# A change to a kernel

A Trainium2 kernel in Tile. Each change is traced through the code before it is run; then its result is given, and at the end why.

## The inputs

From the reference program:

~~~python
D_MODEL = 1024
BATCH = 1
SEQ = 256
DEPTH = 2
N_MIXERS = 2
N_HEADS = 8
HEAD_DIM = D_MODEL // N_HEADS
DIFF_HALF = HEAD_DIM // 2
MOBA_BLOCK = 256
MOBA_TOPK = 3
Q_BLOCK = 128
D_FF = -(-8 * D_MODEL // (3 * 256)) * 256
N_BUCKETS = 32
MAX_EXACT = N_BUCKETS // 2
MAX_DISTANCE = 2048
N_MOBA_LAYERS = (DEPTH + 1) // 2
N_DIFF_LAYERS = DEPTH // 2
RMS_EPS = 1e-6
NEG_INF = -1e30
DEPTH_2 = 1
D_MIX = D_MODEL
D_POOL = D_MIX // 2
D_LRU = D_MIX - D_POOL
POOL_WINDOWS = (2, 4, 8, 16)
N_POOL_GROUPS = len(POOL_WINDOWS)
POOL_GROUP_WIDTH = D_POOL // N_POOL_GROUPS
LRU_HEADS = 8
LRU_BLOCK = D_LRU // LRU_HEADS
CONV_WIDTH = 4
LRU_C = 8.0
D_FF_2 = 4 * D_MODEL
PLE_DIM = 256
D_IN_PROJ = D_POOL + D_LRU + D_LRU
_drawn_inputs = setup_inputs
def setup_inputs(seed=0):
    out = dict(first_inputs(seed))
    for name, value in second_inputs(seed + 1).items():
        if name != "x":
            out[name + "_2"] = value
    return out
def setup_inputs(seed=0):
    import zlib
    import numpy as np
    out = dict(_drawn_inputs(seed))
    spreads = {}
    factors = {'pool_b_2': 8.0,
     'pool_scale_2': 3.873,
     'conv_b_2': 8.0,
     'gate_a_b_2': 64.0,
     'gate_x_b_2': 64.0,
     'norm_ple_g_2': 36.693,
     'b_ple_gate_2': 200.0}
    for name, (base, spread) in spreads.items():
        noise = np.random.default_rng([zlib.crc32(name.encode()), seed]).standard_normal(out[name].shape)
        drawn = base * np.exp(spread * noise) if base else spread * noise
        out[name] = __import__('jax').numpy.asarray(drawn.astype(out[name].dtype))
    for name, factor in factors.items():
        out[name] = (out[name] * factor).astype(out[name].dtype)
    return out
~~~

## The kernel

This version passes the check below. Parts that the changes do not touch are left out, as marked.

~~~python
import math
from contextlib import ExitStack
import concourse.bass as bass
import concourse.tile as tile
from concourse import mybir
from concourse._compat import with_exitstack
from concourse.masks import make_identity
F32 = mybir.dt.float32
F32R = mybir.dt.float32r
AF = mybir.ActivationFunctionType
ALU = mybir.AluOpType
AX = mybir.AxisListType
P = 128
D = 1024
NH = 8
DFF = 2816
DFF2 = 4096
EPS = 1e-6
LAM0 = 0.8 - 0.6 * math.exp(-0.3)
NEG = -1e30
LAG = 8
NSP = 10
NRAW = 3
NMOD = 5
def c_act(n):
    return 0.08 + 0.833e-3 * n
def c_dve(n):
    return 0.1 + 1.04e-3 * n
def c_dve2(n):
    return 0.1 + 0.52e-3 * n
LAT = {"P": 0.2, "A": 0.15, "V": 0.15, "G": 0.15, "D": 0.0}
MARGIN = 0.2
class Ev:
    __slots__ = ("t",)
    def __init__(self):
        self.t = None
class Slot:
    __slots__ = ("tile", "t", "ring")
    def __init__(self, tile, ring):
        self.tile, self.t, self.ring = tile, 0.0, ring
    def release(self, t):
        self.t = max(self.t, t)
        self.ring.free.append(self)
class Ring:
    def __init__(self, tiles):
        self.free = [Slot(x, self) for x in tiles]
    def take(self):
        if not self.free:
            return None
        s = min(self.free, key=lambda z: z.t)
        self.free.remove(s)
        return s
class Sched:
    def __init__(self):
        self.clk = {k: 0.0 for k in "PAVGD"}
        self.th = []
        self.seq = 0
    def spawn(self, gen):
        self.seq += 1
        t = [gen, self.seq, None, None]
        self.th.append(t)
        self.advance(t, None)
    def advance(self, t, val):
        try:
            t[2] = t[0].send(val)
        except StopIteration:
            t[2] = None
            self.th.remove(t)
    def run(self):
        while self.th:
            moved = False
            for t in list(self.th):
                r = t[2]
                if r is None:
                    continue
                if r[0] == "ev":
                    if r[1].t is not None:
                        self.advance(t, r[1].t)
                        moved = True
                elif r[0] == "acq":
                    s = r[1].take()
                    if s is not None:
                        self.advance(t, s)
                        moved = True
            if moved:
                continue
            best = None
            for t in self.th:
                r = t[2]
                if r[0] != "E":
                    continue
                _, eng, dur, ready, pen, gate = r
                if callable(pen):
                    pen = pen()
                if gate is not None and not gate():
                    continue
                start = max(self.clk[eng], ready)
                key = (start + pen, pen, t[1])
                if best is None or key < best[0]:
                    best = (key, t, start)
            if best is None:
                raise RuntimeError(f"stuck: {[(x[0].__name__, x[2]) for x in self.th]}")
            _, t, start = best
            eng, dur = t[2][1], t[2][2]
            self.clk[eng] = start + dur
            self.advance(t, start + dur + LAT[eng])
def PE(dur, ready=0.0, pen=-0.3, gate=None):
    return ("E", "P", dur, ready + MARGIN, pen, gate)
def ACT(n, ready=0.0, pen=0.0):
    return ("E", "A", c_act(n), ready, pen, None)
def DVE(n, ready=0.0, pen=0.0):
    return ("E", "V", c_dve(n), ready, pen, None)
def DVE2(n, ready=0.0, pen=0.0):
    return ("E", "V", c_dve2(n), ready, pen, None)
def POOL(dur, ready=0.0):
    return ("E", "G", dur, ready, 0.0, None)
def prio(gen, pen):
    val = None
    while True:
        try:
            r = gen.send(val)
        except StopIteration as e:
            return e.value
        if r[0] == "E" and r[1] in "AV":
            r = r[:4] + (r[4] + pen, r[5])
        val = yield r
def EV(e):
    return ("ev", e)
def ACQ(r):
    return ("acq", r)
@with_exitstack
def model_kernel(ctx: ExitStack, tc: tile.TileContext, a: dict, out: bass.AP):
    nc = tc.nc
    S = Sched()
    V, A, G, T, SP = nc.vector, nc.scalar, nc.gpsimd, nc.tensor, nc.sync
    sb = ctx.enter_context(tc.tile_pool(name="sb", bufs=1))
    ps = ctx.enter_context(tc.tile_pool(name="ps", bufs=1, space=bass.MemoryType.PSUM))
    dr = ctx.enter_context(tc.tile_pool(name="dr", bufs=1, space=bass.MemoryType.DRAM))
    def mk(name, n, dt=F32, rows=P):
        return sb.tile([rows, n] if isinstance(n, int) else [rows, *n], dt, name=name, tag=name)
    sp_ring = Ring([mk(f"sp{i}", (2, 1024), F32R) for i in range(NSP)])
    raw_ring = Ring([mk(f"raw{i}", 2048) for i in range(NRAW)])
    mod_ring = Ring([mk(f"mod{i}", 1024) for i in range(NMOD)])
    acc_ring = Ring([mk(f"acc{i}", 1024) for i in range(2)])
    X = [[mk(f"x{b}{h}", 512) for h in range(2)] for b in range(2)]
    XS = [[mk(f"xs{b}{i}", (2, 4, P), F32R) for i in range(3)] for b in range(2)]
    kT = mk("kT", 2048)
    BI = mk("bi", 2048)
    raw_ext = Ring([kT, BI])
    VV = [[mk(f"v{b}{h}", 512) for h in range(2)] for b in range(2)]
    acc_q = Ring([VV[0][i // 2][:, (i % 2) * 256:(i % 2) * 256 + 256] for i in range(4)])
    QT = [mk(f"qT{b}", 1024) for b in range(2)]
    hn_ring = [Ring([mk(f"hn{b}{i}", 512) for i in range(2)]) for b in range(2)]
    e_ring = [Ring([mk(f"e{b}{i}", 512) for i in range(2)]) for b in range(2)]
    pt_ring = [Ring([mk(f"pt{b}{i}", 256) for i in range(4)]) for b in range(2)]
    st_ring = [Ring([mk(f"st{b}{i}", 8) for i in range(6)]) for b in range(2)]
    A_ring = [Ring([ps.tile([P, 512], F32, name=f"A{b}{i}", tag=f"A{b}{i}") for i in range(2)]) for b in range(2)]
    U_ring = [Ring([ps.tile([P, 512], F32, name=f"U{b}", tag=f"U{b}")]) for b in range(2)]
    t_ring = Ring([ps.tile([P, 512], F32, name=f"t{i}", tag=f"t{i}") for i in range(2)])
    ident = mk("ident", P)
    ones = mk("ones", P, F32R)
    nhalf = mk("nhalf", 4)
    cT = mk("cT", 8)
    cols = mk("cols", 64)
    junk = mk("junk", 512, mybir.dt.bfloat16)
    lamc = mk("lamc", 1)
    ls4 = mk("ls4", 4)
    hlast = mk("hlast", 4)
    stream = []
    units = []
    stage = [0]
    def add_w(kind, dst, srcs):
        u = []
        for i in range(2):
            q = {"kind": kind, "ev": Ev(), "uses": 2, "slot": None, "stage": stage[0]}
            units.append(q)
            u.append(q)
        stream.append({"t": "w", "dst": dst, "srcs": srcs, "u": u, "ev": Ev()})
    def w_U(w, c0):
        for h in range(2):
            w_Uh(w, c0, h)
    def w_UG(w, j):
        v = w.rearrange("(k p) (g n) -> p k g n", p=P, g=2)
        for h in range(2):
            def dst(r):
                z = r.rearrange("p (k g n) -> p k g n", k=4, g=2)
                return [z[:, :, 0], z[:, :, 1]]
            add_w("U", dst, [v[:, 4 * h:4 * h + 4, g, 256 * j:256 * j + 256] for g in range(2)])
    def w_D(w, k0):
        v = w.rearrange("(k p) n -> p k n", p=P)
        add_w("D", lambda r: [r.rearrange("p (k n) -> p k n", k=2)], [v[:, k0:k0 + 2, :]])
    mods = {}
    def add_mod(name, row, uses=2):
        m = {"t": "mod", "row": row, "raw": Ev(), "ev": [Ev() for _ in range(4)], "uses": uses, "slot": None, "plain": True}
        mods[name] = m
        if row is not None:
            stream.append(m)
        return m
    SEC = {"sh_a": 0, "s_a": 1, "gg_a": 2, "sh_f": 3, "s_f": 4, "gg_f": 5}
    NG = {"s_a": 0, "gg_a": 1, "s_f": 2, "gg_f": 3}
    def ada(layer, sec, width=1024, pe=(0, 0, 0, 0)):
        m = {"t": "mod", "row": a["norm_g"][layer, NG[sec]] if sec in NG else None, "raw": Ev(),
             "ev": [Ev() for _ in range(4)], "uses": 2, "slot": None, "plain": False}
        mods[f"{sec}{layer}"] = m
        w = a["ada_w"][layer].rearrange("(k p) n -> p k n", p=P)
        nk = 2048 // width
        res = [m]
        for c0 in range(0, 1024, width):
            col = SEC[sec] * 1024 + c0
            accum = {"slot": None, "ev": Ev()}
            for k in range(0, 8, nk):
                res.append({"t": "ada", "sec": sec, "m": m, "k": k, "nk": nk, "c0": c0, "w": width,
                            "src": w[:, k:k + nk, col:col + width], "brow": a["ada_b"][layer, col:col + width],
                            "acc": accum, "ev": Ev(), "pe": pe[c0 // 256]})
        return res
    def weave(ws, extra):
        base = len(stream)
        for f in ws:
            f()
        own = stream[base:]
        del stream[base:]
        n, k, done = len(own), len(extra), 0
        for i, e in enumerate(own):
            while done < k and done * n < (i + 1) * k - 0 and done < round((i + 1) * k / n):
                stream.append(extra[done])
                done += 1
            stream.append(e)
        stream.extend(extra[done:])
    FIRST = [(0, 0), (1, 0), (0, 1), (1, 1), (2, 0), (2, 1), (0, 2), (1, 2), (0, 3), (1, 3), (2, 2), (2, 3)]
    def w_QK(w, i):
        v = w.rearrange("(k p) n -> p k n", p=P)
        def dst(r):
            z = r.rearrange("p (c k n) -> p c k n", c=2, k=2)
            return [z[:, 0], z[:, 1]]
        add_w("U", dst, [v[:, 2 * i:2 * i + 2, c0:c0 + 512] for c0 in (0, 1024)])
    def w_Uh(w, c0, h):
        v = w.rearrange("(k p) n -> p k n", p=P)
        add_w("U", lambda r: [r.rearrange("p (k n) -> p k n", k=4)], [v[:, 4 * h:4 * h + 4, c0:c0 + 512]])
    def qkv(w):
        return [lambda c=c: w_U(w, c) for c in (0, 1024, 2048, 512, 1536, 2560)]
    def wo(w):
        return [lambda k=k: w_D(w, k) for k in (0, 2, 4, 6)]
    def ffn_w(w1, w2):
        fs = []
        for j in range(12):
            if j < 11:
                fs.append(lambda j=j: w_UG(w1, j))
            if j:
                fs.append(lambda j=j: w_D(w2, 2 * (j - 1)))
        return fs
    def fn(gen):
        return {"t": "fn", "gen": gen}
    def use_done(m, t):
        m["uses"] -= 1
        m["slot"].t = max(m["slot"].t, t)
        if m["uses"] == 0:
            m["slot"].release(t)
    def flat(x):
        return x.rearrange("p a b -> p (a b)")
    def transposes(dst, src, n, ready):
        t = ready
        for i in range(n):
            t = yield PE(0.115, ready)
            T.transpose(dst[:, i * P:(i + 1) * P], src[:, i * P:(i + 1) * P], ident)
        return t
    def bcast(row, n):
        return bass.AP(tensor=row.tensor, offset=row.offset, ap=[[0, P], [1, n]])
    def dma_thread():
        seen = 0
        for e in stream:
            if e["t"] in ("ada", "w"):
                ring = raw_ext if seen < 14 and seen % 5 < 2 else raw_ring
                seen += 1
            if e["t"] == "fn":
                yield from e["gen"]()
            elif e["t"] == "mod":
                s = yield ACQ(mod_ring)
                e["slot"] = s
                if e["row"] is None:
                    e["raw"].t = s.t
                else:
                    t = yield ("E", "D", 1.47, s.t, 0.0, None)
                    SP.dma_start(s.tile, bcast(e["row"], 1024))
                    e["raw"].t = t + 2.0
                    if e["plain"]:
                        for q in e["ev"]:
                            q.t = t + 2.0
            elif e["t"] == "ada":
                if e["k"] == 0:
                    S.spawn(ada_init(e))
                s = yield ACQ(ring)
                e["raw_slot"] = s
                t = yield ("E", "D", 2.93, s.t, 0.0, None)
                SP.dma_start(s.tile.rearrange("p (k n) -> p k n", n=e["w"]), e["src"])
                e["ev"].t = t + 2.0
            else:
                s = yield ACQ(ring)
                e["raw_slot"] = s
                t = yield ("E", "D", 2.93, s.t, 0.0, None)
                for d, src in zip(e["dst"](s.tile), e["srcs"]):
                    SP.dma_start(d, src)
                e["ev"].t = t + 2.0
    def ada_init(e):
        s = yield ACQ(acc_q if e["w"] == 256 else acc_ring)
        e["acc"]["slot"] = s
        t = yield POOL(0.2 + 0.9e-3 * e["w"], s.t)
        G.memset(s.tile[:, 0:e["w"]], 0.0)
        t = yield ACT(0, t)
        A.dma_start(s.tile[0:1, 0:e["w"]], e["brow"].rearrange("(o n) -> o n", o=1))
        e["acc"]["ev"].t = t + 2.5
    PEN_S = 0.2
    PEN_A = 0.2
    PEN_C = -0.1
    PEN_W = -0.02
    PEN_E = 0.0
    PEN_L = -0.3
    PEN_T = 0.1
    PEN_Q = 0.0
    PEN_M = -0.1
    def split_thread():
        prev = None
        for e in stream:
            if e["t"] == "ada":
                yield EV(e["ev"])
                yield EV(e["acc"]["ev"])
                s = p = None
                if e["k"] + e["nk"] == 8:
                    s = yield ACQ(sp_ring)
                if e["pe"] > 4:
                    p = yield ACQ(t_ring)
                if e["k"] == 0:
                    prev = e["acc"]["ev"]
                nxt = Ev()
                S.spawn(ada_part(e, s, p, prev, nxt))
                prev = nxt
            elif e["t"] == "w":
                tr = yield EV(e["ev"])
                left = [2]
                for i, u in enumerate(e["u"]):
                    s = yield ACQ(sp_ring)
                    S.spawn(split_one(e["raw_slot"], i, u, s, tr, left))
    def split_one(raw, i, u, s, tr, left):
        src = raw.tile[:, i * 1024:(i + 1) * 1024]
        t = yield ACT(1024, max(tr, s.t), PEN_S)
        A.activation(s.tile[:, 0], src, AF.Copy)
        t = yield DVE(1024, t, PEN_S)
        V.tensor_tensor(s.tile[:, 1], src, s.tile[:, 0].bitcast(F32), op=ALU.subtract)
        u["slot"] = s
        u["ev"].t = t
        left[0] -= 1
        raw.t = max(raw.t, t)
        if left[0] == 0:
            raw.release(t)
    def ada_part(e, s, p, prev, nxt):
        raw, acc, w = e["raw_slot"], e["acc"]["slot"], e["w"]
        tp = yield EV(prev)
        tc_ = yield EV(c_ev)
        t = t0 = max(tp, tc_, e["ev"].t)
        ac = acc.tile[:, 0:w]
        ks = list(range(e["nk"]))
        pd = Ev()
        if p is not None:
            S.spawn(ada_pe(p, raw.tile, ks[:e["pe"]], w, t0, pd))
        for k in ks[e["pe"]:]:
            kc = e["k"] + k
            t = yield DVE(w, t, PEN_A)
            V.scalar_tensor_tensor(ac, raw.tile[:, k * w:(k + 1) * w], cT[:, kc:kc + 1], ac, ALU.mult, ALU.add)
        nxt.t = t
        if e["pe"]:
            if p is None:
                p = yield ACQ(t_ring)
                S.spawn(ada_pe(p, raw.tile, ks[:e["pe"]], w, t0, pd))
            tq = yield EV(pd)
            raw.t = max(raw.t, tq)
        raw.release(t)
        if s is not None:
            t1 = yield ACT(w, max(t, s.t))
            A.activation(s.tile[:, 0, 0:w], ac, AF.Copy)
            t2 = yield DVE(w, t1)
            V.tensor_tensor(s.tile[:, 1, 0:w], ac, s.tile[:, 0, 0:w].bitcast(F32), op=ALU.subtract)
            acc.release(t2)
            S.spawn(ada_fin(e["sec"], e["m"], s, e["c0"], w, t2, p))
    def ada_pe(p, raw, ks, w, t0, ev):
        for i, k in enumerate(ks):
            t = yield PE(1.7e-3 * w, max(t0, p.t))
            T.matmul(p.tile[:, 0:w], VV[1][k // 4][:, (k % 4) * P:(k % 4 + 1) * P], raw[:, k * w:(k + 1) * w],
                     start=(i == 0), stop=False)
        ev.t = t
    def ada_fin(sec, m, s, c0, w, t0, held):
        if held is None:
            yield EV(m["raw"])
        n = min(w, 512)
        for o in range(0, w, n):
            if held is None:
                p = yield ACQ(t_ring)
            else:
                p = held
            ws, cs, pt = slice(o, o + n), slice(c0 + o, c0 + o + n), p.tile[:, 0:n]
            t = yield PE(0.86e-3 * n, max(t0, p.t))
            T.matmul(pt, ones, s.tile[:, 0, ws], start=held is None, stop=False)
            T.matmul(pt, ones, s.tile[:, 1, ws], start=False, stop=True)
            if o + n == w:
                s.release(t)
            if held is not None:
                yield EV(m["raw"])
            mt = m["slot"].tile[:, cs]
            if sec[:2] == "sh":
                t = yield ACT(n, max(t, m["raw"].t))
                A.activation(mt, pt, AF.Copy)
            elif sec[:2] == "s_":
                t = yield DVE(n, max(t, m["raw"].t))
                V.scalar_tensor_tensor(mt, pt, 1.0, mt, ALU.add, ALU.mult)
            else:
                t = yield DVE(n, max(t, m["raw"].t))
                V.tensor_tensor(mt, pt, mt, op=ALU.mult)
            p.release(t)
            for q in range((c0 + o) // 256, (c0 + o + n) // 256):
                m["ev"][q].t = t
    def mod_ready(m, c0, n):
        t = 0.0
        for q in range(c0 // 256, (c0 + n) // 256):
            z = yield EV(m["ev"][q])
            t = max(t, z)
        return t
    pos = [0, 0]
    done = [0, 0]
    def W(b, kind, xs, outs, first, last, ready):
# ... lines 428 to 432 left out
        gate = (lambda: n - done[1] < LAG) if b == 0 else None
        t = yield PE(1.31, max(ready, tu), (lambda: 0.02 if units[min(done[0], len(units) - 1)]["stage"] == u["stage"] else PEN_W)
                     if b else 0.0, gate)
        sp = u["slot"].tile
        for i in range(2):
            xt, c = xs[i] if kind == "U" else xs[0]
            o = outs[0] if kind == "U" else outs[i]
            mv = slice(i * 512, i * 512 + 512)
            st = first and (i == 0 or kind == "D")
            en = last and (i == 1 or kind == "D")
            T.matmul(o, xt[:, 0, c, :], sp[:, 0, mv], start=st, stop=False)
            T.matmul(o, xt[:, 0, c, :], sp[:, 1, mv], start=False, stop=False)
            T.matmul(o, xt[:, 1, c, :], sp[:, 0, mv], start=False, stop=en)
        done[b] = n + 1
        u["uses"] -= 1
        if u["uses"] == 0:
            u["slot"].release(t)
        return t
    def rstd(b, st, ready):
        t = yield DVE(1, ready)
        V.tensor_scalar(st[:, 2:3], st[:, 0:1], st[:, 1:2], EPS, op0=ALU.add, op1=ALU.add)
        t = yield POOL(0.47, t)
        G.tensor_tensor(st[:, 3:4], st[:, 2:3], nhalf[:, 0:1], op=ALU.pow)
        return t
    def square(src, acc, ready):
        n = src.shape[-1]
        t = yield ACT(n + 108, ready)
        A.activation(junk[:, 0:n], src, AF.Square, scale=1.0 / 32, accum_out=acc)
        return t
    def split_T(b, src, dst, c0, n, ready, ev, scale=None, after=None, free=()):
        if after is not None:
            yield EV(after)
# ... lines 465 to 480 left out
        for z in (ev if isinstance(ev, list) else [ev]):
            z.t = t
    def norm_T(b, st, rs_t, s, sh, xt_ev, n=512):
        for c0 in range(0, 1024, n):
            h, cs = c0 // 512, slice(c0, c0 + n)
# ... lines 486 to 489 left out
                                   s["slot"].tile[:, cs], ALU.mult, ALU.mult)
# ... lines 491 to 496 left out
                V.tensor_tensor(hn.tile[:, 0:n], hn.tile[:, 0:n], sh["slot"].tile[:, cs], op=ALU.add)
                if c0 + n == 1024:
                    use_done(sh, t)
            S.spawn(split_T(b, hn.tile, XS[b][h], c0 % 512 // P, n // P, t, xt_ev[c0 // 256:(c0 + n) // 256], free=(hn,)))
    def renorm(b, acc, t_acc, gg, s, sh, xt_ev):
        hn = [None, None]
        if gg is not None:
# ... lines 504 to 509 left out
                V.tensor_tensor(hn[h].tile, acc[h].tile, gg["slot"].tile[:, h * 512:h * 512 + 512], op=ALU.mult)
# ... lines 511 to 529 left out
            V.tensor_tensor(hn[h].tile, X[b][h], s["slot"].tile[:, h * 512:h * 512 + 512], op=ALU.mult)
        use_done(s, tx)
        t_rs = yield from rstd(b, st2.tile, t)
        for h in range(2):
# ... lines 534 to 540 left out
                V.scalar_tensor_tensor(hn[h].tile, hn[h].tile, st2.tile[:, 3:4], sh["slot"].tile[:, cs], ALU.mult, ALU.add)
# ... lines 542 to 545 left out
            S.spawn(prio(split_T(b, hn[h].tile, XS[b][h], 0, 4, t, xt_ev[2 * h:2 * h + 2], free=(hn[h],)), PEN_C))
    def xs_full(b, ks):
        return [(XS[b][k // 4], k % 4) for k in ks]
    def attention(b, layer, xt_ev):
# ... lines 550 to 566 left out
            t = yield from W(b, "U", xs_full(b, (2 * i, 2 * i + 1)), [s.tile], i == 0, i == 3, max(tx, s.t))
# ... lines 568 to 576 left out
        acc = []
# ... lines 578 to 582 left out
            t = yield from W(b, "D", [(XS[b][2 if k < 4 else 0], k % 4)], [acc[0].tile, acc[1].tile], k == 0, k == 7,
                             max(to, acc[0].t, acc[1].t))
        return acc, t
    def evac_v(b, g, s, t, ev):
        t = yield ACT(512, t)
        A.activation(VV[b][g], s.tile, AF.Copy)
        s.release(t)
        ev.t = t
# ... lines 591 to 594 left out
        A.activation(hn.tile, s.tile, AF.Copy, scale=sc)
# ... lines 596 to 617 left out
        ev.t = t
# ... lines 619 to 626 left out
        nk = P * (b + 1)
# ... lines 628 to 657 left out
    def sub_norm(b, us, ss, dst, ev, t):
        hn = yield ACQ(hn_ring[b])
        st = ss.tile
# ... lines 661 to 669 left out
        yield from split_T(b, hn.tile, dst, 0, 4, t, ev, scale=cols[:, 40:41], free=(hn,))
    def att_slot(b, layer, g, s0, per, nk, maps, us, ss, ready, cnt, av, sc_done):
        e = yield ACQ(e_ring[b])
        p = yield ACQ(t_ring)
        st = yield ACQ(st_ring[b])
# ... lines 675 to 722 left out
        t0 = max(t, p.t)
# ... lines 724 to 740 left out
        t0 = max(t, us.t)
# ... lines 742 to 768 left out
        acc = []
# ... lines 770 to 774 left out
                    t = yield from W(b, "U", xs_full(b, (2 * i, 2 * i + 1)), [us.tile], i == 0, i == 3, max(tx, us.t))
# ... lines 776 to 784 left out
                    t = yield from W(b, "D", [(XS[b][2], c)], [acc[0].tile, acc[1].tile], j == 1 and k == 0,
                                     j == nj and k == nd - 1, max(th, acc[0].t, acc[1].t))
                dd[j - 1].t = t
        return acc, t
    def evac_glu(b, j, us, t, ev, dd):
        e = yield ACQ(e_ring[b])
        g, u = us.tile[:, 0:256], us.tile[:, 256:512]
        w, z = e.tile[:, 0:256], e.tile[:, 256:512]
        t = yield ACT(256, max(t, e.t))
        A.activation(w, g, AF.Tanh, scale=0.5)
        t = yield DVE(256, t)
        V.scalar_tensor_tensor(w, w, 1.0, g, ALU.add, ALU.mult)
        t = yield DVE(256, t)
        V.tensor_tensor(z, w, u, op=ALU.mult)
        us.release(t)
        yield from split_T(b, z, XS[b][2], 2 * (j % 2), 2, t, ev, scale=0.5, free=(e,))
    def evac_relu2(b, j, us, t, ev, dd):
        e = yield ACQ(e_ring[b])
        t = yield ACT(512, max(t, e.t))
        A.activation(e.tile, us.tile, AF.Relu)
        us.release(t)
        t = yield ACT(512, t)
        A.activation(e.tile, e.tile, AF.Square)
        yield from split_T(b, e.tile, XS[b][2], 0, 4, t, ev, after=dd[j - 1] if j else None, free=(e,))
# ... lines 809 to 835 left out
    def scratch():
        for i in range(3):
            s = yield ACQ(mod_ring)
            scr.append(s)
        scr_ev.t = max(s.t for s in scr)
    def to_channels(b, s, t, dst, width, off, prev, halo, evs):
        hn = yield ACQ(hn_ring[b])
        t = yield ACT(512, max(t, hn.t))
# ... lines 844 to 858 left out
    def r3(x):
        return x.rearrange("p (i c) -> p i c", i=4)
# ... lines 861 to 874 left out
        t0 = tt
        for gi, dst in ((0, r2), (1, bb)):
# ... lines 877 to 893 left out
        t2 = t
# ... lines 895 to 899 left out
        A.activation(mu, mu, AF.Sqrt, scale=-0.25)
# ... lines 901 to 906 left out
        V.tensor_tensor(bb, bb, mu, op=ALU.mult)
# ... lines 908 to 927 left out
        dst = XS[b][2]
# ... lines 929 to 940 left out
        A.activation(e.tile, e.tile, AF.Copy, scale=0.044715, bias=1.0)
        t = yield DVE(512, t)
        V.tensor_tensor(e.tile, e.tile, s.tile, op=ALU.mult)
        t = yield ACT(512, t)
        A.activation(e.tile, e.tile, AF.Tanh, scale=math.sqrt(2.0 / math.pi))
# ... lines 946 to 948 left out
        ev.t = t
# ... lines 950 to 966 left out
        def fin(g, z):
            if b:
                return [(P, lambda: V.scalar_tensor_tensor(d[:, g, :], z, 1.0 / (2 << g), u[:, g, 16:144], ALU.mult,
                                                           ALU.subtract))]
            return [(P, lambda: V.tensor_tensor(d[:, g, :], z, inv[:, g, :], op=ALU.mult))]
# ... lines 972 to 983 left out
        t0 = max(t, p.t)
# ... lines 985 to 993 left out
        dst = XS[b][0]
# ... lines 995 to 1008 left out
                t = yield from W(b, "U", xs_full(b, (2 * i, 2 * i + 1)), [s.tile], i == 0, i == 3, max(tx, s.t))
# ... lines 1010 to 1015 left out
        acc = []
# ... lines 1017 to 1021 left out
            t = yield from W(b, "D", [(XS[b][2 if k >= 4 else 0], k % 4)], [acc[0].tile, acc[1].tile], n == 0, n == 7,
                             max(ty, acc[0].t, acc[1].t))
# ... lines 1024 to 1026 left out
    def load_p():
        for b in range(2):
            t = yield EV(lru_done[b])
            t = yield ("E", "D", 0.4, t, 0.0, None)
            SP.dma_start(QT[b][:, 512:768], a["p_2"][0, 0, b * P:(b + 1) * P, :])
            S.spawn(p_T(b, t + 2.0))
    def p_T(b, t):
        yield from split_T(b, QT[b][:, 512:768], XS[b][2], 0, 2, t, pT_ev[b], after=mlp_done[b])
    def ple_proj(b):
        for c in range(2):
            us = yield ACQ(U_ring[b])
            tp = yield EV(pT_ev[b])
            t = yield from W(b, "U", [(XS[b][2], 0), (XS[b][2], 1)], [us.tile], True, True, max(tp, us.t))
            S.spawn(evac_pp(b, c, us, t))
    pp_ev = [[Ev(), Ev()], [Ev(), Ev()]]
    def evac_pp(b, c, us, t):
        t = yield ACT(512, t)
        A.activation(VV[b][c], us.tile, AF.Copy)
        us.release(t)
        pp_ev[b][c].t = t
    def ple_gate(b, xt_ev):
        acc = []
# ... lines 1049 to 1053 left out
            t = yield from W(b, "D", xs_full(b, (k,)), [acc[0].tile, acc[1].tile], k == 0, k == 7,
                             max(tx, acc[0].t, acc[1].t))
        st = yield ACQ(st_ring[b])
# ... lines 1057 to 1065 left out
            V.tensor_tensor(e.tile, acc[h].tile, bm["slot"].tile[:, hs], op=ALU.add)
# ... lines 1067 to 1085 left out
            V.scalar_tensor_tensor(hn.tile, X[b][h], st.tile[:, 3:4], fm["slot"].tile[:, hs], ALU.mult, ALU.mult)
# ... lines 1087 to 1095 left out
    def rows(b):
        t = yield EV(x_ev[b])
        st = yield ACQ(st_ring[b])
# ... lines 1099 to 1102 left out
        S.spawn(norm_T(b, st, t, mods["s_a0"], mods["sh_a0"], xt_ev, 256))
        def again(acc, t, gg, s, sh):
            ev = [Ev() for _ in range(4)]
            S.spawn(prio(renorm(b, acc, t, mods.get(gg), mods[s], mods.get(sh), ev), PEN_C))
            return ev
# ... lines 1108 to 1113 left out
        acc, t = yield from mixer(b, xt_ev)
        xt_ev = again(acc, t, "", "nmlp", "")
        acc, t = yield from ffn(b, xt_ev, 8, 4, evac_relu2)
# ... lines 1117 to 1120 left out
    share = (6, 3, 3, 3)
    sa, sh = ada(0, "s_a", 256, share), ada(0, "sh_a", 256, share)
    wq = a["moba_w_qkv"][0]
    for i in range(4):
        stream.append(sa[1 + i])
        if i == 0:
            stream.extend([fn(lambda: load_x(0)), sa[0], sh[0]])
        stream.append(sh[1 + i])
        w_QK(wq, i)
        if i == 0:
            stream.append(fn(lambda: load_x(1)))
        if i % 2:
            w_Uh(wq, 2048, i // 2)
        if i == 0:
            stream.append(fn(lambda: load_bias()))
    w0 = qkv(wq)[3:] + wo(a["moba_w_o"][0])
    e0 = [fn(lambda: read_bias())] + ada(0, "gg_a") + ada(0, "s_f") + ada(0, "sh_f")
    cut = ((3,6),(7,11))
    for (i, j), (k, l) in zip(zip((0,) + cut[0], cut[0] + (7,)), zip((0,) + cut[1], cut[1] + (16,))):
        weave(w0[i:j], e0[k:l])
    stage[0] += 1
    weave(ffn_w(a["ffn_w_in"][0], a["ffn_w_out"][0]),
          ada(0, "gg_f") + ada(1, "s_a") + ada(1, "sh_a") + ada(1, "gg_a") + [fn(lambda: load_vecs())] + ada(1, "s_f"))
    stage[0] += 1
    dq = qkv(a["diff_w_qkv"][0])
# ... lines 1146 to 1158 left out
    for j in range(9):
# ... lines 1160 to 1164 left out
        if j == 2:
# ... lines 1166 to 1168 left out
            add_mod("nfin", a["norm_final_g_2"])
    stage[0] += 1
    wp = a["w_ple_proj_2"][0].rearrange("(k p) n -> p k n", p=P)
    add_w("U", lambda r: [r[:, 0:1024].rearrange("p (k n) -> p k n", k=2), r[:, 1024:2048].rearrange("p (k n) -> p k n", k=2)],
          [wp[:, :, 0:512], wp[:, :, 512:1024]])
    for k in (0, 2, 4, 6):
        w_D(a["w_ple_gate_2"][0], k)
    small = {}
    def load_x(b):
        t = yield ("E", "D", 1.5, 0.0, 0.0, None)
        for h in range(2):
            SP.dma_start(X[b][h], a["x"][0, b * P:(b + 1) * P, h * 512:h * 512 + 512])
        x_ev[b].t = t + 2.0
    def load_bias():
        f0, f1 = small["f0"], small["f1"]
        t = yield ("E", "D", 0.2, 0.0, 0.0, None)
        SP.dma_start(f0.tile[0:32, 0:8], a["rel_bias"])
        SP.dma_start(f1.tile[0:33, 0:384], a["onehot"])
        S.spawn(prep_bias(f0, f1, t + 2.0))
# ... lines 1188 to 1232 left out
    r1 = dr.tile([8, 384], F32, name="r1", tag="r1")
    def prep_bias(f0, f1, t0):
        w2 = f1.tile
        p = yield ACQ(t_ring)
# ... lines 1237 to 1245 left out
        r1_ev.t = t + 3.0
    r1_ev = Ev()
    def free_ext():
        for i in range(2):
            yield ACQ(raw_ext)
        ext_ev.t = 0.0
    def read_bias():
        S.spawn(free_ext())
        yield EV(ext_ev)
        t = yield EV(r1_ev)
        t = yield ("E", "D", 2.93, t, 0.0, None)
        src = bass.AP(tensor=r1.tensor, offset=r1.offset, ap=[[1, P], [384, 8], [1, 256]])
        SP.dma_start(BI.rearrange("p (h j) -> p h j", j=256), src)
        bias_ev.t = t + 2.0
    def prep_cols(t0):
        w = QT[0]
        r = 41
# ... lines 1263 to 1271 left out
        V.tensor_scalar(c(20, 8), c(20, 8), 0.5, None, op0=ALU.mult)
        V.tensor_tensor(c(32), c(32), c(36), op=ALU.mult)
# ... lines 1274 to 1308 left out
_INS = ['x', 'c', 'rel_bias', 'ada_w', 'ada_b', 'norm_g', 'moba_w_qkv', 'moba_w_o', 'diff_w_qkv', 'diff_w_o',
# ... lines 1310 to 1313 left out
_OUTS = [((1, 256, 1024), 'float32')]
def _constants():
    import numpy as np
    onehot = np.zeros((33, 384), np.float32)
    for m in range(384):
        rel = m - 127
        if rel < 0:
            onehot[32, m] = 1.0
            continue
        big = 16 + int(math.log(max(rel, 1) / 16) / math.log(2048 / 16) * 16) if rel >= 16 else 0
        onehot[rel if rel < 16 else min(big, 31), m] = 1.0
    inv = np.stack([1.0 / np.minimum(np.arange(128) + 1, w) for w in (2, 4, 8, 16)]).astype(np.float32)
    return {"onehot": onehot, "inv": inv.reshape(-1)}
def kernel(**inputs):
# ... lines 1328 to 1336 left out
    for name, v in data.items():
        arrays[f"in_{name}_dram"] = v
        args[name] = nc.dram_tensor(f"in_{name}_dram", v.shape, _mybir.dt.from_np(v.dtype), kind="ExternalInput").ap()
    dt = _mybir.dt.from_np(_np.dtype(_OUTS[0][1]))
    out = nc.dram_tensor("out_0_dram", _OUTS[0][0], dt, kind="ExternalOutput").ap()
# ... lines 1342 to 1346 left out
~~~

## The check

Each version is built for the chip and then run in the instruction-level simulator with its race detector on. The run must end, and the outputs must be finite and agree with the reference within bounds. A version can fail by a data race, a semaphore race, a deadlock, NaN or inf, wrong values, a read of memory that it has not written, or a refusal by the build. The simulator fills memory that was never written with NaN and refuses most reads of bytes that still belong to an earlier tile. Tile gives a tile its slot at its first write; tiles of one tag take their slots in the order in which the code first writes them, while other ready work may be reordered; a deadlock over slots is found when the kernel is built.

## Change 1, to the kernel above

~~~diff
--- before.py
+++ after.py
@@ -19,8 +19,9 @@
 LAM0 = 0.8 - 0.6 * math.exp(-0.3)
 NEG = -1e30
 LAG = 8
-NSP = 10
-NRAW = 3
+NPAGE = 26
+NRAW = 8
+NEXT = 28
 NMOD = 5
 def c_act(n):
     return 0.08 + 0.833e-3 * n
@@ -78,7 +79,7 @@
                         self.advance(t, r[1].t)
                         moved = True
                 elif r[0] == "acq":
-                    s = r[1].take()
+                    s = r[1].take() if len(r) < 3 or r[2]() else None
                     if s is not None:
                         self.advance(t, s)
                         moved = True
@@ -138,15 +139,14 @@
     dr = ctx.enter_context(tc.tile_pool(name="dr", bufs=1, space=bass.MemoryType.DRAM))
     def mk(name, n, dt=F32, rows=P):
         return sb.tile([rows, n] if isinstance(n, int) else [rows, *n], dt, name=name, tag=name)
-    sp_ring = Ring([mk(f"sp{i}", (2, 1024), F32R) for i in range(NSP)])
-    raw_ring = Ring([mk(f"raw{i}", 2048) for i in range(NRAW)])
+    pages = Ring([mk(f"pg{i}", 1024, F32R) for i in range(NPAGE)])
     mod_ring = Ring([mk(f"mod{i}", 1024) for i in range(NMOD)])
-    acc_ring = Ring([mk(f"acc{i}", 1024) for i in range(2)])
     X = [[mk(f"x{b}{h}", 512) for h in range(2)] for b in range(2)]
     XS = [[mk(f"xs{b}{i}", (2, 4, P), F32R) for i in range(3)] for b in range(2)]
     kT = mk("kT", 2048)
     BI = mk("bi", 2048)
-    raw_ext = Ring([kT, BI])
+    ext = Ring([z[:, i * 1024:(i + 1) * 1024] for z in (kT, BI) for i in range(2)])
+    acc_ring = Ring([mk(f"acc{i}", 1024) for i in range(1)])
     VV = [[mk(f"v{b}{h}", 512) for h in range(2)] for b in range(2)]
     acc_q = Ring([VV[0][i // 2][:, (i % 2) * 256:(i % 2) * 256 + 256] for i in range(4)])
     QT = [mk(f"qT{b}", 1024) for b in range(2)]
@@ -169,26 +169,22 @@
     stream = []
     units = []
     stage = [0]
-    def add_w(kind, dst, srcs):
-        u = []
-        for i in range(2):
-            q = {"kind": kind, "ev": Ev(), "uses": 2, "slot": None, "stage": stage[0]}
-            units.append(q)
-            u.append(q)
-        stream.append({"t": "w", "dst": dst, "srcs": srcs, "u": u, "ev": Ev()})
-    def w_U(w, c0):
-        for h in range(2):
-            w_Uh(w, c0, h)
+    def add_w(kind, src, shape=None):
+        u = {"kind": kind, "ev": Ev(), "uses": 2, "hi": None, "lo": None, "stage": stage[0]}
+        units.append(u)
+        stream.append({"t": "w", "src": src, "u": u, "ev": Ev()})
+    def w_U(w, c0, ks=(0, 2, 4, 6)):
+        v = w.rearrange("(k p) n -> p k n", p=P)
+        for k in ks:
+            add_w("U", v[:, k:k + 2, c0:c0 + 512])
     def w_UG(w, j):
         v = w.rearrange("(k p) (g n) -> p k g n", p=P, g=2)
-        for h in range(2):
-            def dst(r):
-                z = r.rearrange("p (k g n) -> p k g n", k=4, g=2)
-                return [z[:, :, 0], z[:, :, 1]]
-            add_w("U", dst, [v[:, 4 * h:4 * h + 4, g, 256 * j:256 * j + 256] for g in range(2)])
+        for k in range(0, 8, 2):
+            add_w("U", v[:, k:k + 2, :, 256 * j:256 * j + 256])
     def w_D(w, k0):
         v = w.rearrange("(k p) n -> p k n", p=P)
-        add_w("D", lambda r: [r.rearrange("p (k n) -> p k n", k=2)], [v[:, k0:k0 + 2, :]])
+        for k in range(k0, k0 + 2):
+            add_w("D", v[:, k:k + 1, :])
     mods = {}
     def add_mod(name, row, uses=2):
         m = {"t": "mod", "row": row, "raw": Ev(), "ev": [Ev() for _ in range(4)], "uses": uses, "slot": None, "plain": True}
@@ -203,15 +199,16 @@
              "ev": [Ev() for _ in range(4)], "uses": 2, "slot": None, "plain": False}
         mods[f"{sec}{layer}"] = m
         w = a["ada_w"][layer].rearrange("(k p) n -> p k n", p=P)
-        nk = 2048 // width
+        nk = 1024 // width
         res = [m]
         for c0 in range(0, 1024, width):
             col = SEC[sec] * 1024 + c0
-            accum = {"slot": None, "ev": Ev()}
+            accum = {"slot": None, "ev": Ev(), "p": None, "on": False}
+            q = pe[c0 // 256]
             for k in range(0, 8, nk):
                 res.append({"t": "ada", "sec": sec, "m": m, "k": k, "nk": nk, "c0": c0, "w": width,
                             "src": w[:, k:k + nk, col:col + width], "brow": a["ada_b"][layer, col:col + width],
-                            "acc": accum, "ev": Ev(), "pe": pe[c0 // 256]})
+                            "acc": accum, "ev": Ev(), "pe": max(0, min(nk, q + k + nk - 8)), "hold": q > 4})
         return res
     def weave(ws, extra):
         base = len(stream)
@@ -228,14 +225,8 @@
         stream.extend(extra[done:])
     FIRST = [(0, 0), (1, 0), (0, 1), (1, 1), (2, 0), (2, 1), (0, 2), (1, 2), (0, 3), (1, 3), (2, 2), (2, 3)]
     def w_QK(w, i):
-        v = w.rearrange("(k p) n -> p k n", p=P)
-        def dst(r):
-            z = r.rearrange("p (c k n) -> p c k n", c=2, k=2)
-            return [z[:, 0], z[:, 1]]
-        add_w("U", dst, [v[:, 2 * i:2 * i + 2, c0:c0 + 512] for c0 in (0, 1024)])
-    def w_Uh(w, c0, h):
-        v = w.rearrange("(k p) n -> p k n", p=P)
-        add_w("U", lambda r: [r.rearrange("p (k n) -> p k n", k=4)], [v[:, 4 * h:4 * h + 4, c0:c0 + 512]])
+        for c0 in (0, 1024):
+            w_U(w, c0, (2 * i,))
     def qkv(w):
         return [lambda c=c: w_U(w, c) for c in (0, 1024, 2048, 512, 1536, 2560)]
     def wo(w):
@@ -265,12 +256,10 @@
         return t
     def bcast(row, n):
         return bass.AP(tensor=row.tensor, offset=row.offset, ap=[[0, P], [1, n]])
+    raw_n = [0]
     def dma_thread():
         seen = 0
         for e in stream:
-            if e["t"] in ("ada", "w"):
-                ring = raw_ext if seen < 14 and seen % 5 < 2 else raw_ring
-                seen += 1
             if e["t"] == "fn":
                 yield from e["gen"]()
             elif e["t"] == "mod":
@@ -285,28 +274,37 @@
                     if e["plain"]:
                         for q in e["ev"]:
                             q.t = t + 2.0
-            elif e["t"] == "ada":
-                if e["k"] == 0:
+            else:
+                seen += 1
+                e["ext"] = False
+                if e["t"] == "ada" and seen <= NEXT and ext.free:
+                    s = yield ACQ(ext)
+                    e["ext"] = True
+                else:
+                    s = yield ("acq", pages, lambda: raw_n[0] < NRAW)
+                    raw_n[0] += 1
+                if e["t"] == "ada" and e["k"] == 0:
                     S.spawn(ada_init(e))
-                s = yield ACQ(ring)
-                e["raw_slot"] = s
-                t = yield ("E", "D", 2.93, s.t, 0.0, None)
-                SP.dma_start(s.tile.rearrange("p (k n) -> p k n", n=e["w"]), e["src"])
-                e["ev"].t = t + 2.0
-            else:
-                s = yield ACQ(ring)
-                e["raw_slot"] = s
-                t = yield ("E", "D", 2.93, s.t, 0.0, None)
-                for d, src in zip(e["dst"](s.tile), e["srcs"]):
-                    SP.dma_start(d, src)
+                e["raw"] = s
+                t = yield ("E", "D", 1.47, s.t, 0.0, None)
+                d, src = s.tile, e["src"]
+                if not e["ext"]:
+                    src = src.bitcast(F32R)
+                if len(src.shape) == 4:
+                    z = d.rearrange("p (k g n) -> p k g n", k=2, g=2)
+                    for g in range(2):
+                        SP.dma_start(z[:, :, g], src[:, :, g])
+                else:
+                    SP.dma_start(d.rearrange("p (k n) -> p k n", n=src.shape[-1]), src)
                 e["ev"].t = t + 2.0
     def ada_init(e):
         s = yield ACQ(acc_q if e["w"] == 256 else acc_ring)
         e["acc"]["slot"] = s
         t = yield POOL(0.2 + 0.9e-3 * e["w"], s.t)
-        G.memset(s.tile[:, 0:e["w"]], 0.0)
+        ac = s.tile
+        G.memset(ac[:, 0:e["w"]], 0.0)
         t = yield ACT(0, t)
-        A.dma_start(s.tile[0:1, 0:e["w"]], e["brow"].rearrange("(o n) -> o n", o=1))
+        A.dma_start(ac[0:1, 0:e["w"]], e["brow"].rearrange("(o n) -> o n", o=1))
         e["acc"]["ev"].t = t + 2.5
     PEN_S = 0.2
     PEN_A = 0.2
@@ -323,70 +321,72 @@
             if e["t"] == "ada":
                 yield EV(e["ev"])
                 yield EV(e["acc"]["ev"])
-                s = p = None
+                s = lo = None
                 if e["k"] + e["nk"] == 8:
-                    s = yield ACQ(sp_ring)
-                if e["pe"] > 4:
-                    p = yield ACQ(t_ring)
+                    s = yield ACQ(pages)
+                    lo = yield ACQ(pages)
+                if e["hold"] and e["acc"]["p"] is None:
+                    e["acc"]["p"] = yield ACQ(t_ring)
                 if e["k"] == 0:
                     prev = e["acc"]["ev"]
                 nxt = Ev()
-                S.spawn(ada_part(e, s, p, prev, nxt))
+                S.spawn(ada_part(e, s, lo, prev, nxt))
                 prev = nxt
             elif e["t"] == "w":
                 tr = yield EV(e["ev"])
-                left = [2]
-                for i, u in enumerate(e["u"]):
-                    s = yield ACQ(sp_ring)
-                    S.spawn(split_one(e["raw_slot"], i, u, s, tr, left))
-    def split_one(raw, i, u, s, tr, left):
-        src = raw.tile[:, i * 1024:(i + 1) * 1024]
+                s = yield ACQ(pages)
+                S.spawn(split_one(e["raw"], e["u"], s, tr))
+    def split_one(raw, u, s, tr):
+        src = raw.tile.bitcast(F32)
         t = yield ACT(1024, max(tr, s.t), PEN_S)
-        A.activation(s.tile[:, 0], src, AF.Copy)
+        A.activation(s.tile, src, AF.Copy)
         t = yield DVE(1024, t, PEN_S)
-        V.tensor_tensor(s.tile[:, 1], src, s.tile[:, 0].bitcast(F32), op=ALU.subtract)
-        u["slot"] = s
+        V.tensor_tensor(raw.tile, src, s.tile.bitcast(F32), op=ALU.subtract)
+        u["hi"], u["lo"] = s, raw
         u["ev"].t = t
-        left[0] -= 1
-        raw.t = max(raw.t, t)
-        if left[0] == 0:
-            raw.release(t)
-    def ada_part(e, s, p, prev, nxt):
-        raw, acc, w = e["raw_slot"], e["acc"]["slot"], e["w"]
+        raw_n[0] -= 1
+    def ada_part(e, s, lo, prev, nxt):
+        raw, acc, w, ad = e["raw"], e["acc"]["slot"], e["w"], e["acc"]
         tp = yield EV(prev)
         tc_ = yield EV(c_ev)
         t = t0 = max(tp, tc_, e["ev"].t)
         ac = acc.tile[:, 0:w]
+        rw = raw.tile if e["ext"] else raw.tile.bitcast(F32)
         ks = list(range(e["nk"]))
         pd = Ev()
-        if p is not None:
-            S.spawn(ada_pe(p, raw.tile, ks[:e["pe"]], w, t0, pd))
+        if e["pe"] and ad["p"] is not None:
+            S.spawn(ada_pe(e, rw, ks[:e["pe"]], w, t0, pd))
         for k in ks[e["pe"]:]:
             kc = e["k"] + k
             t = yield DVE(w, t, PEN_A)
-            V.scalar_tensor_tensor(ac, raw.tile[:, k * w:(k + 1) * w], cT[:, kc:kc + 1], ac, ALU.mult, ALU.add)
+            V.scalar_tensor_tensor(ac, rw[:, k * w:(k + 1) * w], cT[:, kc:kc + 1], ac, ALU.mult, ALU.add)
         nxt.t = t
         if e["pe"]:
-            if p is None:
-                p = yield ACQ(t_ring)
-                S.spawn(ada_pe(p, raw.tile, ks[:e["pe"]], w, t0, pd))
+            if ad["p"] is None:
+                ad["p"] = yield ACQ(t_ring)
+                S.spawn(ada_pe(e, rw, ks[:e["pe"]], w, t0, pd))
             tq = yield EV(pd)
             raw.t = max(raw.t, tq)
         raw.release(t)
+        if not e["ext"]:
+            raw_n[0] -= 1
         if s is not None:
             t1 = yield ACT(w, max(t, s.t))
-            A.activation(s.tile[:, 0, 0:w], ac, AF.Copy)
-            t2 = yield DVE(w, t1)
-            V.tensor_tensor(s.tile[:, 1, 0:w], ac, s.tile[:, 0, 0:w].bitcast(F32), op=ALU.subtract)
+            A.activation(s.tile[:, 0:w], ac, AF.Copy)
+            t2 = yield DVE(w, max(t1, lo.t))
+            V.tensor_tensor(lo.tile[:, 0:w], ac, s.tile.bitcast(F32)[:, 0:w], op=ALU.subtract)
             acc.release(t2)
-            S.spawn(ada_fin(e["sec"], e["m"], s, e["c0"], w, t2, p))
-    def ada_pe(p, raw, ks, w, t0, ev):
-        for i, k in enumerate(ks):
+            S.spawn(ada_fin(e["sec"], e["m"], s, lo, e["c0"], w, t2, ad["p"]))
+    def ada_pe(e, rw, ks, w, t0, ev):
+        p = e["acc"]["p"]
+        for k in ks:
+            kc = e["k"] + k
             t = yield PE(1.7e-3 * w, max(t0, p.t))
-            T.matmul(p.tile[:, 0:w], VV[1][k // 4][:, (k % 4) * P:(k % 4 + 1) * P], raw[:, k * w:(k + 1) * w],
-                     start=(i == 0), stop=False)
+            T.matmul(p.tile[:, 0:w], VV[1][kc // 4][:, (kc % 4) * P:(kc % 4 + 1) * P], rw[:, k * w:(k + 1) * w],
+                     start=not e["acc"]["on"], stop=False)
+            e["acc"]["on"] = True
         ev.t = t
-    def ada_fin(sec, m, s, c0, w, t0, held):
+    def ada_fin(sec, m, s, lo, c0, w, t0, held):
         if held is None:
             yield EV(m["raw"])
         n = min(w, 512)
@@ -397,10 +397,11 @@
                 p = held
             ws, cs, pt = slice(o, o + n), slice(c0 + o, c0 + o + n), p.tile[:, 0:n]
             t = yield PE(0.86e-3 * n, max(t0, p.t))
-            T.matmul(pt, ones, s.tile[:, 0, ws], start=held is None, stop=False)
-            T.matmul(pt, ones, s.tile[:, 1, ws], start=False, stop=True)
+            T.matmul(pt, ones, s.tile[:, ws], start=held is None, stop=False)
+            T.matmul(pt, ones, lo.tile[:, ws], start=False, stop=True)
             if o + n == w:
                 s.release(t)
+                lo.release(t)
             if held is not None:
                 yield EV(m["raw"])
             mt = m["slot"].tile[:, cs]
@@ -433,20 +434,21 @@
         gate = (lambda: n - done[1] < LAG) if b == 0 else None
         t = yield PE(1.31, max(ready, tu), (lambda: 0.02 if units[min(done[0], len(units) - 1)]["stage"] == u["stage"] else PEN_W)
                      if b else 0.0, gate)
-        sp = u["slot"].tile
+        hi, lo = u["hi"].tile, u["lo"].tile
         for i in range(2):
             xt, c = xs[i] if kind == "U" else xs[0]
             o = outs[0] if kind == "U" else outs[i]
             mv = slice(i * 512, i * 512 + 512)
             st = first and (i == 0 or kind == "D")
             en = last and (i == 1 or kind == "D")
-            T.matmul(o, xt[:, 0, c, :], sp[:, 0, mv], start=st, stop=False)
-            T.matmul(o, xt[:, 0, c, :], sp[:, 1, mv], start=False, stop=False)
-            T.matmul(o, xt[:, 1, c, :], sp[:, 0, mv], start=False, stop=en)
+            T.matmul(o, xt[:, 0, c, :], hi[:, mv], start=st, stop=False)
+            T.matmul(o, xt[:, 0, c, :], lo[:, mv], start=False, stop=False)
+            T.matmul(o, xt[:, 1, c, :], hi[:, mv], start=False, stop=en)
         done[b] = n + 1
         u["uses"] -= 1
         if u["uses"] == 0:
-            u["slot"].release(t)
+            u["hi"].release(t)
+            u["lo"].release(t)
         return t
     def rstd(b, st, ready):
         t = yield DVE(1, ready)
@@ -1122,21 +1124,21 @@
     sa, sh = ada(0, "s_a", 256, share), ada(0, "sh_a", 256, share)
     wq = a["moba_w_qkv"][0]
     for i in range(4):
-        stream.append(sa[1 + i])
+        stream.extend(sa[1 + 2 * i:3 + 2 * i])
         if i == 0:
             stream.extend([fn(lambda: load_x(0)), sa[0], sh[0]])
-        stream.append(sh[1 + i])
+        stream.extend(sh[1 + 2 * i:3 + 2 * i])
         w_QK(wq, i)
         if i == 0:
             stream.append(fn(lambda: load_x(1)))
         if i % 2:
-            w_Uh(wq, 2048, i // 2)
+            w_U(wq, 2048, (2 * i - 2, 2 * i))
         if i == 0:
             stream.append(fn(lambda: load_bias()))
     w0 = qkv(wq)[3:] + wo(a["moba_w_o"][0])
     e0 = [fn(lambda: read_bias())] + ada(0, "gg_a") + ada(0, "s_f") + ada(0, "sh_f")
-    cut = ((3,6),(7,11))
-    for (i, j), (k, l) in zip(zip((0,) + cut[0], cut[0] + (7,)), zip((0,) + cut[1], cut[1] + (16,))):
+    cut = ((3, 6), (11, 19))
+    for (i, j), (k, l) in zip(zip((0,) + cut[0], cut[0] + (7,)), zip((0,) + cut[1], cut[1] + (28,))):
         weave(w0[i:j], e0[k:l])
     stage[0] += 1
     weave(ffn_w(a["ffn_w_in"][0], a["ffn_w_out"][0]),
@@ -1169,8 +1171,8 @@
             add_mod("nfin", a["norm_final_g_2"])
     stage[0] += 1
     wp = a["w_ple_proj_2"][0].rearrange("(k p) n -> p k n", p=P)
-    add_w("U", lambda r: [r[:, 0:1024].rearrange("p (k n) -> p k n", k=2), r[:, 1024:2048].rearrange("p (k n) -> p k n", k=2)],
-          [wp[:, :, 0:512], wp[:, :, 512:1024]])
+    for h in range(2):
+        add_w("U", wp[:, :, h * 512:h * 512 + 512])
     for k in (0, 2, 4, 6):
         w_D(a["w_ple_gate_2"][0], k)
     small = {}
@@ -1246,8 +1248,8 @@
         r1_ev.t = t + 3.0
     r1_ev = Ev()
     def free_ext():
-        for i in range(2):
-            yield ACQ(raw_ext)
+        for i in range(4):
+            yield ACQ(ext)
         ext_ev.t = 0.0
     def read_bias():
         S.spawn(free_ext())
~~~

### Trace

1. The diff, in order.
   - Constants: NSP goes, NPAGE=26, NRAW=8, NEXT=28.
   - `Sched.run`: "acq" may carry a gate.
   - Tiles: `pages` (F32R, 1024 wide) replaces `sp_ring` and `raw_ring`; `ext` is four halves of `kT` and `BI`; `acc_ring` has one tile.
   - `add_w`, `w_U`, `w_UG`, `w_D`, `w_QK`: one unit per entry, with `hi` and `lo` pages.
   - `ada`: `nk = 1024 // width`, shared `p` and `on`, `pe` per entry, `hold`.
   - `dma_thread`: gated page, `src.bitcast(F32R)`, SP DMA into the page.
   - `ada_init`: a rename only.
   - `split_thread`, `split_one`, `ada_part`, `ada_pe`, `ada_fin`, `W`: `hi` and `lo` are separate pages, with a weight unit's `lo` written over the raw page.
   - Opening stream, `cut`, ple projection, `free_ext`: recounted.

2. Space. Before: 10·8192 + 3·8192 + 2·4096 = 114688 bytes per partition. After: 26·4096 + 4096 = 110592. The total shrinks by 4096, and PSUM is unchanged.

3. Do the units still arrive in the order in which they are consumed? For i=0 the stream gives q0, k0. For i=1 it gives q1, k1, then v at k=0 and k=2. `FIRST` begins (0,0),(1,0),(0,1),(1,1),(2,0),(2,1), which matches. At i=3, `(2*i - 2, 2*i)` is (4, 6), the last two V units. `w_D` now adds two units per call, as the two halves did before. The ple projection still adds two. The order holds.

4. Layout of a GLU unit. The page is viewed as `(k g n)` with k=2, g=2, n=256. `mv` for i=0 covers 0:512, which is k=0 with both gates. `evac_glu` reads g at 0:256 and u at 256:512. This agrees.

5. Ada list lengths. Width 256 gives nk=4 and two entries per column block, so `sa` has 1+8=9 items, and the slices 1:3, 3:5, 5:7, 7:9 use them all. Width 1024 gives nk=1 and 9 items, so `e0` has 1+27=28, the final bound in the weave.

6. Share 6: k=0 gives min(4, 6+0+4-8)=2, and k=4 gives min(4,6)=4. PE takes chunks 0, 1, 4..7; DVE takes 2 and 3. Share 3: k=0 gives max(0,-1)=0, and k=4 gives 3, so PE takes 4, 5, 6 and DVE the rest. All eight chunks are taken once, and `kc` indexes both `cT` and `VV[1]`.

7. Can the second entry's matmul start the group again and clear the first? `start=not e["acc"]["on"]` is evaluated as the instruction is written, and `on` becomes True right after. One group therefore has one start. The later constant matmuls use `start=held is None`, False here. The Trainium skill's PSUM page says a matmul without first_mm adds where the bit is set, so the sum is kept.

8. Can the pages run out for good? At the limit, 8 pages are raw, leaving 18. Batch half 0 runs at most LAG=8 units ahead: `n - done[1] < LAG` needs units n-7..n, 16 pages. 8+16=24 leaves two, enough for `s` and `lo` of a closing ada entry. A split turns a raw page into `lo`, lowers `raw_n` and takes one page for `hi`. No cycle shows.

9. One accumulator. `ada_init` of the next section waits for `acc.release(t2)`. The closing part of the previous section already has its `s` and `lo`, acquired before it was spawned, and needs only ACT and DVE. Raws of the next section lie behind it in the stream. It closes.

10. `ext`: i=0 uses two `sa` and two `sh` entries, the four halves. `free_ext` takes four and sets `ext_ev`, after which `ext.free` is empty and later ada entries fall to pages. `BI` is then written by the bias DMA, after the last reader released it. How attention waits for `kT` is left out.

11. In-place split: ACT reads the raw page into `hi`; then DVE computes `src - hi` into the same addresses it reads. Same start and same step, 4-byte elements, so there is no partial overlap. Two SBUF inputs both start at partition 0.

12. Are the new DMA operands legal? The page is `mk(f"pg{i}", 1024, F32R)`, so `d` is float32r. The source is made `src.bitcast(F32R)`, and the instruction is `SP.dma_start(...)`. In the old code the destination was `raw{i}`, F32, with an F32 source. The question is whether matching labels avoid a cast. The Trainium skill's page "DMA: Bandwidth & Descriptors" says no: a float32r source is read as float32, so any float32r destination counts as a cast, and casting belongs to the GpSimd queue alone. It adds that this limit is enforced at build time. SP is a hardware-descriptor queue.

13. When is it reached? The first four stream entries that take a half of `ext` or a page are ada with `ext` True: F32 halves and F32 sources, legal. The fifth is the q0 weight from `w_QK(wq, 0)`. `e["ext"]` is False, so `src` is bitcast and `SP.dma_start(d.rearrange(...), src)` writes `pg0` as float32r. Every `w` entry of the stream takes this path, the GLU ones through `z[:, :, g]`. No branch views the destination as F32, though the readers do (`raw.tile.bitcast(F32)`).

14. Does the source bitcast rescue it? It makes the two declared types equal, which would satisfy a plain comparison of labels. By the rule in step 12 the source falls back to float32 while the destination stays float32r, so the pair differs. A builder that compares only labels would let it through, and that is the remaining doubt.

15. Weighing. Paging, counts, accumulation groups, stream order and the in-place subtraction close on the printed lines. The float32r destination on the SP queue does not: it occurs on every schedule, from the first weight load, before any simulation. The forecast is a refusal by the build over a casting DMA on a hardware-descriptor queue. If the builder accepts equal labels, nothing else found would fail the run.

Verdict before the run: the build refuses it (chance of passing: 40 in 100).

### Result

The version was refused by the build.

~~~text
ValueError: only gpsimd can initiate dmas that cast (dtypes that differ, or float32r to float32r), but attempted to cast in_=AP(tensor=DRamTensorHandle(name='in_moba_w_qkv_dram', shape=VecI64([1, 1024, 3072]), dtype=dt.float32r, base_partition=0, manual_sbuf_range=None, manual_base_name=None, donated_from=None), offset=0, ap=[[3072, 128], [393216, 2], [1, 512]], const_val=None, runtime_checks=(), dep_tracking_offset=None) to out=AP(tensor=Tile(name='pg2_65', shape=VecI64([128, 1024]), dtype=dt.float32r, base_partition=0, manual_sbuf_range=None, manual_base_name=None, donated_from=None), offset=0, ap=[[1024, 128], [512, 2], [1, 512]], const_val=None, runtime_checks=(), dep_tracking_offset=None)
  line 1310, in model_kernel: S.run()
  line 107, in run: self.advance(t, start + dur + LAT[eng])
  line 66, in advance: t[2] = t[0].send(val)
  line 298, in dma_thread: SP.dma_start(d.rearrange("p (k n) -> p k n", n=src.shape[-1]), src)
~~~

## Trying a fix

Steps 12 and 13 found it: the refused call is `SP.dma_start(d.rearrange(...), src)` at line 298, where `src` from `in_moba_w_qkv_dram` and `out` in `pg2_65` are both float32r. Both sides need F32 views; the readers already bitcast, and GLU loads share `d` and `src`.

~~~diff
--- before.py
+++ after.py
@@ -290,5 +290,5 @@
                 d, src = s.tile, e["src"]
                 if not e["ext"]:
-                    src = src.bitcast(F32R)
+                    d = d.bitcast(F32)
                 if len(src.shape) == 4:
                     z = d.rearrange("p (k g n) -> p k g n", k=2, g=2)
~~~

All page loads now pair an F32 source with an F32 view of the page, so the SP queue copies without a cast. Bytes, shapes and slots stay as they were. The low part is still written as float32r by VectorE before its matmul reads it. The remaining risk is a build rule on float32r matmul operands that also counts the earlier F32 write of the page, or a stuck page schedule hidden so far. Both weigh less than the cure. Chance of passing: 72 in 100.

The patched version was refused by the build.

~~~text
DOES NOT COMPILE: [INTERNAL_ERROR] [NCC_INLA001] Unhandled exception with message: === BIR verification failed ===
Reason: Instruction output is consumed by FP32r matmult I-199 but is not rounded to FP32r
Instruction: I-591
Opcode: DMACopy
Instruction Source: (DMACopy: I-591)Source Kernel "kernel:"File "kernel.py",line 298
Output index: 0
Argument AP:
Access Pattern: [[1024,128],[512,2],[1,512]]
Offset: 0
Memory Location: {pg0_63}@SB<0,1152>(128x4096)#Internal DebugInfo: <pg0_63||[128, 1024]>
[cut]
~~~

### A second try, on top of the first

The first try cured the cast, and the fault that it hid now shows: its patch fell short. The DMACopy I-591 at line 298 writes `pg0_63` through an F32 view, while the float32r matmul I-199 consumes that memory location, so its output counts as not rounded; the message is cut after that. The change set this off by making each raw page also serve as `hi` or `lo`: `pages` are matmul operands and DMA targets in turn. SP may not write float32r, and a rounding load would lose the low part. The repair tried here gives raw loads F32 tiles of their own and takes `lo` from `pages`, for weights and ada entries alike. At 4096 bytes each, 20 pages, 7 raw tiles and one accumulator make 114688 bytes, the total before the change.

~~~diff
--- before.py
+++ after.py
@@ -20,6 +20,6 @@
 NEG = -1e30
 LAG = 8
-NPAGE = 26
-NRAW = 8
+NPAGE = 20
+NRAW = 7
 NEXT = 28
 NMOD = 5
@@ -141,4 +141,5 @@
         return sb.tile([rows, n] if isinstance(n, int) else [rows, *n], dt, name=name, tag=name)
     pages = Ring([mk(f"pg{i}", 1024, F32R) for i in range(NPAGE)])
+    raw_ring = Ring([mk(f"raw{i}", 1024) for i in range(NRAW)])
     mod_ring = Ring([mk(f"mod{i}", 1024) for i in range(NMOD)])
     X = [[mk(f"x{b}{h}", 512) for h in range(2)] for b in range(2)]
@@ -257,5 +258,4 @@
     def bcast(row, n):
         return bass.AP(tensor=row.tensor, offset=row.offset, ap=[[0, P], [1, n]])
-    raw_n = [0]
     def dma_thread():
         seen = 0
@@ -277,11 +277,8 @@
             else:
                 seen += 1
-                e["ext"] = False
                 if e["t"] == "ada" and seen <= NEXT and ext.free:
                     s = yield ACQ(ext)
-                    e["ext"] = True
                 else:
-                    s = yield ("acq", pages, lambda: raw_n[0] < NRAW)
-                    raw_n[0] += 1
+                    s = yield ACQ(raw_ring)
                 if e["t"] == "ada" and e["k"] == 0:
                     S.spawn(ada_init(e))
@@ -289,6 +286,4 @@
                 t = yield ("E", "D", 1.47, s.t, 0.0, None)
                 d, src = s.tile, e["src"]
-                if not e["ext"]:
-                    d = d.bitcast(F32)
                 if len(src.shape) == 4:
                     z = d.rearrange("p (k g n) -> p k g n", k=2, g=2)
@@ -336,14 +331,15 @@
                 tr = yield EV(e["ev"])
                 s = yield ACQ(pages)
-                S.spawn(split_one(e["raw"], e["u"], s, tr))
-    def split_one(raw, u, s, tr):
-        src = raw.tile.bitcast(F32)
+                lo = yield ACQ(pages)
+                S.spawn(split_one(e["raw"], e["u"], s, lo, tr))
+    def split_one(raw, u, s, lo, tr):
+        src = raw.tile
         t = yield ACT(1024, max(tr, s.t), PEN_S)
         A.activation(s.tile, src, AF.Copy)
-        t = yield DVE(1024, t, PEN_S)
-        V.tensor_tensor(raw.tile, src, s.tile.bitcast(F32), op=ALU.subtract)
-        u["hi"], u["lo"] = s, raw
+        t = yield DVE(1024, max(t, lo.t), PEN_S)
+        V.tensor_tensor(lo.tile, src, s.tile.bitcast(F32), op=ALU.subtract)
+        u["hi"], u["lo"] = s, lo
         u["ev"].t = t
-        raw_n[0] -= 1
+        raw.release(t)
     def ada_part(e, s, lo, prev, nxt):
         raw, acc, w, ad = e["raw"], e["acc"]["slot"], e["w"], e["acc"]
@@ -352,5 +348,5 @@
         t = t0 = max(tp, tc_, e["ev"].t)
         ac = acc.tile[:, 0:w]
-        rw = raw.tile if e["ext"] else raw.tile.bitcast(F32)
+        rw = raw.tile
         ks = list(range(e["nk"]))
         pd = Ev()
@@ -369,6 +365,4 @@
             raw.t = max(raw.t, tq)
         raw.release(t)
-        if not e["ext"]:
-            raw_n[0] -= 1
         if s is not None:
             t1 = yield ACT(w, max(t, s.t))
~~~

No DMA writes a page any more: only ScalarE and VectorE write them, as float32r, and raw tiles feed only F32 readers. The new risk is count. Half 0 may run eight units ahead, 16 pages of 20, which leaves two pairs, as the ten old slots did; raw tiles hold 7168 columns against 6144 before. The single accumulator and the left-out lines could still hide a stuck schedule or a fault of values, but none shows in the printed code. Chance of passing: 83 in 100.

The patched version passed the check.

The run confirms that F32 raw tiles apart from the float32r pages pass build and simulator; the patched version was not run on a chip. The patch cures both refusals. It gives up the shared pool and writing `lo` over the loaded page, and keeps the smaller units, `ext` and the single accumulator. The split into 20 pages and 7 raw tiles was not tested alone. That a rounding load would lose the low part was not run either.

## Why change 1 failed

Two rules decide. The first is the one that the Trainium skill's "DMA: Bandwidth & Descriptors" gives: a float32r destination always casts, and casting is for GpSimd alone, so equal labels do not help. The second comes from the second run: the build refuses a memory location that a float32r matmul consumes if a DMA from a kernel input also writes it as F32. A page that takes raw loads and matmul operands in turn therefore fails on SP under either label: as float32r by the first rule, as F32 by the second.

Before the change both were met. Loads landed in the F32 tiles of `raw_ring`, and ACT and DVE wrote the two parts into an `sp_ring` tile declared F32R.

On a chip. The build refuses this version, so no program exists and nothing reaches a chip.

The trace in hindsight. The forecast was right, by the right cause. Step 12 decided it, and step 13 named the right transfer, the first q weight.

One false detail: step 13 says "writes `pg0` as float32r"; the message names `pg2_65`. The likely reason is that `split_thread` had already taken two pages, `s` and `lo`, for the closing `ada` entry.

Step 15 lets nothing else fail once the load is accepted. The trace did not look at what it means that one page is both a DMA target and a float32r matmul operand, and the second refusal came from there.

The recounts of steps 2, 5 and 6 hold: 114688 against 110592 bytes, 28 items, six chunks on PE for share 6.

The first result settles step 14's doubt: equal labels are not accepted. Step 8's conclusion holds for 26 shared pages: the first patched version kept them and came as far as BIR verification, so `S.run()` did not end as stuck. Its 8+16=24 leaves out units already split but not yet read by the first half, which `split_thread` limits only by free pages. Step 10 left the `kT` hand-over to lines that are left out.

To carry over. When a change lets a plain load land directly in a float32r tile, check which queue issues it: on any queue but GpSimd's it is refused as a casting DMA, even if the source is bitcast to float32r as well. Viewing the tile as F32 does not rescue a load from a kernel input where a float32r matmul consumes the same tile: give the load an F32 tile of its own.
